# A change to a kernel

A Trainium2 kernel in raw Bass. Each change is traced through the code before it is run; then its result is given, and at the end why.

## The inputs

From the reference program:

~~~python
D_MODEL = 1024
BATCH = 1
SEQ = 512
DEPTH = 2
N_MIXERS = 2
EPS = 1e-6
NEG_INF = -1e30
HG_HEADS = 8
HG_DK = 128
HG_DV = D_MODEL // HG_HEADS
HG_CHUNK = 64
NSA_HEADS = 16
NSA_KV = 4
NSA_GROUP = NSA_HEADS // NSA_KV
NSA_HD = D_MODEL // NSA_HEADS
CMP_LEN = 32
CMP_STRIDE = 16
SEL_LEN = 64
SEL_TOPK = 16
WINDOW = 512
Q_BLOCK = 32
FORCED_SCORE = 1e4
D_FF = 2816
CONV_W = 3
DEPTH_2 = 1
D_MIX = D_MODEL
ATT_WIDTH = D_MIX // 2
POOL_WIDTH = D_MIX - ATT_WIDTH
HEAD_DIM = 64
N_HEADS = ATT_WIDTH // HEAD_DIM
IDX_HEADS = 4
IDX_DIM = 64
IDX_ROPE_DIM = 32
INDEX_TOPK = 256
POOL_WINDOWS = (2, 4, 8, 16)
N_POOL_GROUPS = len(POOL_WINDOWS)
POOL_CH = POOL_WIDTH // N_POOL_GROUPS
ROPE_THETA = 10000.0
NORM_EPS = 1e-6
Q_BLOCK_2 = 128
IN_SPLITS = (ATT_WIDTH, ATT_WIDTH, ATT_WIDTH, IDX_HEADS * IDX_DIM, IDX_DIM, IDX_HEADS, POOL_WIDTH)
IN_COLS = sum(IN_SPLITS)
_drawn_inputs = setup_inputs
def setup_inputs(seed=0):
    out = dict(first_inputs(seed))
    for name, value in second_inputs(seed + 1).items():
        if name != "x":
            out[name + "_2"] = value
    return out
def setup_inputs(seed=0):
    import zlib
    import numpy as np
    out = dict(_drawn_inputs(seed))
    spreads = {}
    factors = {'norm_mix': 4.153,
     'norm_ffn': 4.608,
     'hg_gnorm': 6.855,
     'nsa_cmp_pe': 4.018,
     'ffn_conv_b': 6.146,
     'ffn1_norm_2': 4.722,
     'mix_norm_2': 4.058,
     'q_norm_2': 8.0,
     'k_norm_2': 8.0,
     'ffn2_norm_2': 7.487,
     'pool_scale_2': 2.713}
    for name, (base, spread) in spreads.items():
        noise = np.random.default_rng([zlib.crc32(name.encode()), seed]).standard_normal(out[name].shape)
        drawn = base * np.exp(spread * noise) if base else spread * noise
        out[name] = __import__('jax').numpy.asarray(drawn.astype(out[name].dtype))
    for name, factor in factors.items():
        out[name] = (out[name] * factor).astype(out[name].dtype)
    return out
~~~

## The kernel

This version passes the check below. Parts that the changes do not touch are left out, as marked.

~~~python
import numpy as np
import concourse.bass as bass
import concourse.mybir as mybir
F32 = mybir.dt.float32
F32R = mybir.dt.float32r
I32 = mybir.dt.int32
ALU = mybir.AluOpType
ACT = mybir.ActivationFunctionType
AX = mybir.AxisListType
P = 128
S = 512
D = 1024
KD = D // P
TT = S // P
FF = 2816
KF = FF // P
EPS = 1e-6
NEG = -1e30
RAW = 4
SPL = 2
# ... lines 21 to 24 left out
class Engine:
    def __init__(self, prog, name, raw):
        self.prog, self.name, self.e = prog, name, raw
        self.sem = prog.nc.alloc_semaphore("done_" + name)
        self.n = 0
        self.seen = {}
    def did(self, instruction, name=None):
        instruction.then_inc(self.sem, 1)
        self.n += 1
        if name is not None:
            self.prog.events[name] = Event(self, self.n, self.prog.loop)
        return instruction
    def wait(self, *names):
        for name in names:
            self.prog.wait(self, name)
    def reach(self, sem, const, step=0):
        loop = self.prog.loop
        if loop is None or step == 0:
            if const > 0:
                self.e.wait_ge(sem, const)
        else:
            assert const > 0, const
            self.e.wait_ge(sem, loop["i"] * step + const)
            self.settle()
    def settle(self, always=False):
        if (always or self.name in ("scalar", "gpsimd")) and self.prog.loop is not None:
            self.e.sem_inc(self.prog.settled[self.name], 1)
class Program:
# ... lines 53 to 56 left out
        self.events = {}
# ... lines 58 to 65 left out
    def wait(self, eng, name):
        loop = self.loop
        ev = self.events.get(name)
        here = ev is not None and loop is not None and ev.loop is loop
        if not here:
            if ev is not None:
                const = ev.const
                if ev.loop is not None:
                    L = ev.loop
                    const += (L["count"] - 1) * L["per"][ev.eng.name]
                key = (ev.eng.name, None)
                if eng.seen.get(key, 0) < const:
                    eng.e.wait_ge(ev.eng.sem, const)
                    eng.seen[key] = const
            if loop is not None and name in loop["last"]:
                producer, k = loop["last"][name]
                src = next(x for x in self.engines if x.name == producer)
                self.wait_iter(eng, src, loop["base"][producer] + k - loop["per"][producer])
            return
        self.wait_iter(eng, ev.eng, ev.const)
# ... lines 86 to 98 left out
    def run_loop(self, name, count, body):
        base = {e.name: e.n for e in self.engines}
        per, last = self.per_loop.get(name, ({e.name: 0 for e in self.engines}, {}))
# ... lines 102 to 119 left out
    cols, at = [], {}
    def put(name, a):
        a = np.asarray(a, np.float32).reshape(P, -1)
        at[name] = (sum(c.shape[1] for c in cols), a.shape[1])
# ... lines 124 to 150 left out
class Kernel:
    def __init__(self, nc, io, const_at, per_loop):
        self.nc, self.io, self.const_at = nc, io, const_at
        self.pr = Program(nc, per_loop)
        self.v, self.a, self.g, self.p, self.s = self.pr.engines
        nc_alloc = nc.alloc_sbuf_tensor_at
        self.at = (nc.sbuf_base + 31) // 32 * 32
        self.used = 0
        def sb(name, shape, dt=F32, at=None):
            size = int(np.prod(shape[1:])) * 4
            if at is None:
                at = self.at
                self.at += (size + 31) // 32 * 32
            assert at + size <= nc.sbuf_usable_end, (name, at + size)
            return nc_alloc(name, shape, dt, offset=at)
        self.sb = sb
# ... lines 167 to 170 left out
        self.h_hi = sb("h_hi", [P, KD, S], F32R)
        self.h_lo = sb("h_lo", [P, KD, S], F32R)
# ... lines 173 to 180 left out
        self.small = sb("small", [P, 256])
        self.scr_at = self.at
        self.arena = self.at
        self.ps = nc.alloc_psum_tensor("ps", [P, 8, S], F32)
# ... lines 185 to 188 left out
        self.s_mm = sem("unit_multiplied")
# ... lines 190 to 194 left out
        self.U = 0
        self.US = 0
        self.M = 0
    def c(self, name):
        o, w = self.const_at[name]
        return self.const[:, o:o + w]
    def load_const(self, dst, src):
        self.nc.scalar.dma_start(dst, src).then_inc(self.s_const, 16)
        self.n_const += 16
    def load_unit(self, halves, k=0, step=0):
# ... lines 205 to 208 left out
        for dst, src in halves(self.w_raw[slot]):
            self.nc.sync.dma_start(dst, src).then_inc(self.s_raw[slot], 16)
    def split_unit(self, cols=1024, k=0, step=0, view=None):
# ... lines 212 to 214 left out
        raw, hi, lo = self.w_raw[u % RAW], self.w_hi[u % SPL], self.w_lo[u % SPL]
        pick = view or (lambda t: t[:, 0:cols])
        for e in (self.a, self.v):
            e.reach(self.s_raw[u % RAW], 32 * (u // RAW + 1), 32 * step // RAW)
            e.reach(self.s_mm, u + 1, step)
        self.nc.scalar.activation(pick(hi), pick(raw), ACT.Copy).then_inc(self.s_hi, 1)
# ... lines 221 to 231 stand in the diff
    def mod_unit(self, layer, part, kt, acc, k, step=0):
        m = self.M + k
        raw = self.m_raw[m % 2]
        if m >= 2:
            self.g.reach(self.s_mac, m - 1, step)
# ... lines 237 to 272 left out
    def feature_products(self, u, banks):
        def products(hi, lo):
# ... lines 275 to 283 left out
    def token_products(self, u, banks, width=512):
        def products(hi, lo):
# ... lines 286 to 295 left out
    def group(self, k, step, banks, pieces, kind="feature", width=512, next_width=None, extra=None):
        self.group_load(k, step, pieces)
        for u in range(4):
            self.p.wait(*([f"h{2 * u}", f"h{2 * u + 1}"]))
            if u == 0:
                self.p.wait(*[f"bank{b}" for b in banks])
# ... lines 302 to 310 left out
    def square_sum(self, kt, bank=7):
# ... lines 312 to 314 left out
        self.p.wait(f"sq{kt % 2}")
        if kt == 0:
            self.p.wait(f"bank{bank}")
# ... lines 318 to 323 stand in the diff
            self.square_sum(kt, bank)
        self.a.wait(f"sq_used{(KD - 1) % 2}")
        self.a.did(nc.scalar.activation(self.rstd[:, :], self.ps[:, bank, :], ACT.Ln, bias=self.eps,
                                        scale=1.0 / D), f"bank{bank}")
        self.a.wait(f"bank{bank}")
        self.a.did(nc.scalar.activation(self.rstd[:, :], self.rstd[:, :], ACT.Exp, scale=-0.5), "rstd")
# ... lines 330 to 357 stand in the diff
        nc.vector.sem_inc(self.s_lo, RAW)
        nc.tensor.sem_inc(self.s_mm, SPL)
        nc.vector.sem_inc(self.v.sem, 8); self.v.n = 8
# ... lines 361 to 367 left out
        at = {}
        def vec(tile, name, src, n):
            lo = sum(k for (t, k) in at.values() if t == tile)
# ... lines 371 to 386 left out
        self.conv = []
        for layer in range(2):
            w = vec(2 + layer, f"conv_w{layer}", io["ffn_conv_w"][layer].rearrange("w (k p) -> (w k) p", p=P), 3 * KF)
            bias = vec(2 + layer, f"conv_b{layer}", io["ffn_conv_b"][layer].rearrange("(k p) -> k p", p=P), KF)
            self.conv.append((w.rearrange("p (w k) -> p w k", w=3), bias))
        n_rows = [sum(k for (t, k) in at.values() if t == tile) for tile in range(4)]
        small = self.small
        self.eps, self.lb, self.oml = small[:, 0:1], small[:, 8:16], small[:, 16:24]
# ... lines 395 to 397 left out
        self.a.wait("eps")
        for tile, n in enumerate(n_rows):
            ins = nc.tensor.transpose(self.ps[:, 4 + tile, 0:n], rows[0:n, tile, :], self.c("ident")[0:n, 0:n])
# ... lines 401 to 406 left out
        for kt in range(KD):
# ... lines 408 to 424 left out
    def lower_bounds(self):
        nc, v, a = self.nc, self.v, self.a
        sc = self.small
        mx, e0, e1 = sc[:, 40:48], sc[:, 48:56], sc[:, 56:64]
        l0, l1 = self.lbp[:, 0, :], self.lbp[:, 1, :]
        v.did(nc.vector.tensor_tensor(mx, l0, l1, ALU.max), "lb_t"); v.wait("lb_t")
# ... lines 431 to 435 left out
        v.did(nc.vector.tensor_tensor(mx, e0, e1, ALU.add), "lb_t"); v.wait("lb_t")
        v.did(nc.vector.reciprocal(mx, mx), "lb_t"); v.wait("lb_t")
        v.did(nc.vector.tensor_tensor(self.lb, e0, mx, ALU.mult), "lb_t")
        v.did(nc.vector.tensor_tensor(self.oml, e1, mx, ALU.mult), "lb")
    def modulation_scales(self, layer):
        nc, v = self.nc, self.v
        for part, gain in ((1, "norm_mix"), (4, "norm_ffn")):
            if f"mod{layer}{part}" not in self.pr.events or f"ms{layer}{part}" in self.pr.events:
                continue
            dst = self.mod[:, layer, part, :]
# ... lines 446 to 452 left out
    def hgrn_in(self):
        nc, w = self.nc, self.io["hg_w_in"]
        self.proj = self.sb("proj", [P, 4 * KD, S], at=self.arena)
        def body(i):
            for gi in range(2):
                banks = range(4 * gi, 4 * gi + 4)
# ... lines 459 to 463 left out
                for e, n in ((self.a, 0), (self.v, 1), (self.a, 2), (self.v, 3)):
                    if n < 2:
                        self.group_done(e, 4 * gi + 3, 8)
                    dst = self.proj[:, bass.ds(i * 8 + gi * 4 + n, 1), :]
# ... lines 468 to 475 left out
    def hgrn_mix(self):
        nc, v, a, g, p = self.nc, self.v, self.a, self.g, self.p
        pr = self.proj
        at = [self.h_at]
# ... lines 480 to 491 left out
        a.wait("bank7"); v.wait("bank6")
# ... lines 493 to 501 left out
        a.wait("bank1", "bank3", "bank5")
# ... lines 503 to 521 left out
        def head(i):
# ... lines 523 to 529 left out
            p.wait("vs", "bank4")
            for c in range(TT):
                ins = nc.tensor.transpose(self.ps[:, 4, c * P:(c + 1) * P], vs[:, c * P:(c + 1) * P], self.c("ident"))
# ... lines 533 to 552 left out
            p.wait("kd", "bank5")
            for c in range(TT):
                ins = nc.tensor.transpose(self.ps[:, 5, c * P:(c + 1) * P], kd[:, c * P:(c + 1) * P], self.c("ident"))
# ... lines 556 to 558 left out
            for m in range(8):
# ... lines 560 to 591 left out
                mask = self.c2[f"level{m}"].bitcast(I32).unsqueeze(1).broadcast_to([P, TT, P])
                if m > 0:
                    v.wait("sc")
# ... lines 595 to 598 left out
            for c in range(3):
                p.wait("bank4", "bank5", "bank7")
                p.did(nc.tensor.matmul(self.ps[:, 7, 0:P], kdT[:, c * P:(c + 1) * P], vT[:, c * P:(c + 1) * P],
                                       start=True, stop=True), "st")
                v.wait("st")
# ... lines 604 to 611 left out
            p.wait("sc", "state_done", "qe", "bank6")
# ... lines 613 to 619 left out
            a.wait("o_done", "osum")
# ... lines 621 to 623 left out
            a.wait("osum", "oo")
# ... lines 625 to 641 left out
    def split_h(self, src, need):
# ... lines 643 to 645 left out
        for kt in range(KD):
            self.a.did(nc.scalar.activation(self.h_hi[:, kt, :], src(kt), ACT.Copy), f"hh{kt % 2}")
            self.v.wait(f"hh{kt % 2}")
            self.v.did(nc.vector.tensor_tensor(self.h_lo[:, kt, :], src(kt), self.h_hi[:, kt, :].bitcast(F32),
                                               ALU.subtract), f"h{kt}")
    def out_proj(self, w, gain, need, extra=None):
        nc = self.nc
        for gi in range(2):
            banks = range(4 * gi, 4 * gi + 4)
# ... lines 655 to 662 left out
    def add_to_x(self, kt, bank, gain):
        x = self.xT[:, kt, :]
        self.v.did(self.nc.vector.scalar_tensor_tensor(x, self.ps[:, bank, :], gain(kt), x, ALU.mult, ALU.add),
                   f"bank{bank}")
        self.pr.events[f"x{kt}"] = self.pr.events[f"bank{bank}"]
    def ffn(self, name, gate_w, up_w, down_w, gain, conv=None, need=(), extra=None, after_up=None):
        nc, v, a, p = self.nc, self.v, self.a, self.p
# ... lines 670 to 676 stand in the diff
                for half, w in enumerate((gate_w, up_w)):
                    yield (slice(0, 2), slice(half * 256, half * 256 + 256)), \
                        w[2 * u * P:(2 * u + 2) * P, cols].rearrange("(kk p) c -> p kk c", p=P)
# ... lines 680 to 724 stand in the diff
            self.M += 8 * (KF // 4)
        up_group(KF - 2, 0, 0, range(0, 4))
        self.U += 4
        def down_unit(kt, k, step, start, stop):
# ... lines 729 to 732 left out
            def products(hi, lo):
                for n in range(KD):
                    out = self.ps[:, n, :]
                    ht = hid_hi[:, bass.ds(kt, 1), :] if not isinstance(kt, int) else hid_hi[:, kt, :]
                    lt = hid_lo[:, bass.ds(kt, 1), :] if not isinstance(kt, int) else hid_lo[:, kt, :]
                    yield out, hi[:, n * P:(n + 1) * P], ht, start, False
# ... lines 739 to 745 stand in the diff
        p.wait("hid0", "hid1", *[f"bank{b}" for b in range(8)])
        for kt in range(2):
            down_unit(kt, 0, 0, kt == 0, False)
            self.U += 1
# ... lines 750 to 752 left out
        n = (KF - 2) // 4 - 1
        self.pr.run_loop(name + "_down", n, down_body)
        self.U += 4 * n
# ... lines 756 to 810 stand in the diff
    def nsa_weights(self):
        nc, io = self.nc, self.io
        self.w1 = self.sb("nsa_w1", [64, 2, 32, 64], at=self.arena + 74752)
        self.w2 = self.small[0:64, 64:192].rearrange("p (a b) -> p a b", a=2)
# ... lines 815 to 821 left out
    def nsa_in(self):
# ... lines 823 to 825 left out
        self.nk = self.sb("nsa_k", [64, 8, S], at=ar + 32768)
        self.nc_kv = self.sb("nsa_ckv", [64, 8, S], at=ar + 49152)
        self.nv = self.sb("nsa_v", [P, TT, S], at=ar + 65536)
        self.gate = self.sb("nsa_gate", [P, TT, 48], at=ar + 73728)
# ... lines 830 to 844 left out
        for gi, (kind, pieces, dsts) in enumerate(groups):
            banks = range(4 * (gi % 2), 4 * (gi % 2) + 4)
# ... lines 847 to 849 left out
            for n, b in enumerate(banks):
                if kind == "feature":
                    dst, tile = dsts[n]
# ... lines 853 to 862 left out
    def nsa_compress(self):
# ... lines 864 to 867 left out
        peT, bias = self.tmp("c_peT", [64, 64]), self.tmp("c_bias", [64, 2])
# ... lines 869 to 873 left out
        p.did(nc.tensor.transpose(self.ps[0:64, 0, 0:64], self.pe_rows[:, :], self.c("ident")[0:64, 0:64]), "peT")
# ... lines 875 to 891 left out
        p.wait("bank1", "bank2", "bank5", "bank6")
        ins = nc.tensor.matmul(self.ps[0:64, 5, 0:124], self.w2[:, 0, :], hs[:, 0, :, :], start=True, stop=True)
        p.did(ins, "kc_p")
        v.wait("kc_p", "kc0")
        v.did(nc.vector.tensor_copy(self.kc[:, :, 0:31], self.ps[0:64, 5, 0:124].rearrange("p (a b) -> p a b", a=4)), "bank5")
# ... lines 897 to 905 left out
    def nsa_mix(self):
        nc, v, a, p, g = self.nc, self.v, self.a, self.p, self.g
        at = [self.h_at]
# ... lines 909 to 914 left out
        for e in (a, v):
            e.wait("bank0", "bank4", "bank5", "bank6", "bank7")
        self.nsa_compress()
        at[0] = self.attention_scratch("n", at[0])
        qst = tmp("n_q", [64, 4, S])
        bs = [tmp(f"n_b{j}", [P, S]) for j in range(2)]
        o_tok = self.sb("o_tok", [P, TT, D], at=self.arena + 74752)
        base = self.arena + 49152
        spc, self_bc, pT, ot1 = (self.sb(f"n_x{i}", [P, S], at=base + i * 2048) for i in range(4))
        st = self.sb("n_stat", [P, 8, 16], at=base + 8192)
        cm, rc, fc = st[:, 0, :], st[:, 1, :], st[:, 2, :]
        mxs = self.sb("n_mx", [P, 8], at=base + 8192 + 512)
        rs = self.sb("n_rs", [P, 2, 4, 2], at=base + 8192 + 576)
# ... lines 928 to 935 stand in the diff
        def body(i):
            a.wait("qk0", "qk1", "cs")
            a.did(nc.scalar.activation(qst[:, :, :], self.nq[:, bass.ds(4 * i, 4), :], ACT.Copy), "qst")
            p.wait("qst", "bank6")
# ... lines 940 to 947 left out
            for j in range(4):
                dst = self_bc[:, :].rearrange("p (t j n) -> p t j n", t=TT, j=4)[:, :, j, :]
                v.did(nc.vector.tensor_scalar(dst, Cc.rearrange("p (t n) -> p t n", t=TT),
                                              slope[:, bass.ds(4 * i + j, 1)], None, ALU.mult), "bc")
            v.wait("bc", "cs")
            v.did(nc.vector.tensor_tensor(spc[:, :], self.ps[:, 6, :], self_bc[:, :], ALU.add), "bank6")
            v.wait("bank6")
# ... lines 955 to 972 left out
                ins = nc.tensor.transpose(self.ps[:, 7, t * P:(t + 1) * P], spc[:, t * P:(t + 1) * P], self.c("ident"))
            p.did(ins, "cT")
            a.wait("cT", "cv")
            a.did(nc.scalar.activation(pT[:, :], self.ps[:, 7, :], ACT.Copy), "bank7")
            p.wait("bank7", "bank6")
# ... lines 978 to 981 left out
            p.did(ins, "cv")
            v.wait("cv", "fc")
            for half in range(2):
                dst = o_tok[:, 2 * half:2 * half + 2, bass.ds(256 * i, 256)].rearrange("p t (j d) -> p t j d", j=4)
# ... lines 986 to 1031 stand in the diff
        for n in range(count):
            kt, b = first + n, n % 4
            self.p.wait(f"bank{b}")
            for t in range(TT):
                ins = nc.tensor.transpose(self.ps[:, b, t * P:(t + 1) * P], src[:, t, n * P:(n + 1) * P], self.c("ident"))
# ... lines 1037 to 1039 left out
            self.v.wait(f"hh{b}")
# ... lines 1041 to 1044 left out
        nc, io, at = self.nc, self.io, self.arena + 89344
# ... lines 1046 to 1053 left out
    def dsa_in(self):
# ... lines 1055 to 1057 left out
        self.tv = self.sb("dsa_v", [P, TT, S], at=ar + 16384)
        self.ti = self.sb("dsa_i", [P, TT, 324], at=ar + 24576)
        self.mask = self.sb("dsa_mask", [P, 10 * P], at=ar + 29760)
        self.qT = self.sb("dsa_qT", [64, 8, S], at=ar + 34880)
        self.kT = self.sb("dsa_kT", [64, 8, S], at=ar + 51264)
# ... lines 1063 to 1066 left out
        for gi, (kind, c0, width, dst) in enumerate(groups):
            banks = range(4 * (gi % 2), 4 * (gi % 2) + 4)
# ... lines 1069 to 1104 left out
    def dsa_mix(self):
# ... lines 1106 to 1118 left out
        off = [0, P, 3 * P, 6 * P]
# ... lines 1120 to 1122 left out
        for t in range(1, TT):
            w = (t + 1) * P
            m = self.mask[:, off[t]:off[t] + w]
            for h in range(4):
# ... lines 1127 to 1131 left out
                a.wait(f"is{j}", f"relu_used{j}")
# ... lines 1133 to 1145 left out
        for n, (x, dst, scale) in enumerate(((self.tq, self.qT, 0.125), (self.tk, self.kT, 1.0))):
# ... lines 1147 to 1170 left out
        for t in range(1, TT):
            w = (t + 1) * P
            m = self.mask[:, off[t]:off[t] + w]
            def rounds(i, m=m, t=t):
                v.wait("mr", f"sc{t}")
# ... lines 1176 to 1182 left out
            v.did(nc.vector.tensor_scalar(m, m, -3.2e38, NEG, ALU.is_gt, ALU.mult), "mask")
# ... lines 1184 to 1186 left out
        src = self.u
        for step in range(4):
            sh, dst = 1 << step, bufs[step % 2]
# ... lines 1190 to 1198 left out
            self.pr.events["pooled"] = self.pr.events[f"pooled{step}"]
            g.wait(f"pooled{step}")
            src = dst
        self.attention_scratch("d", hb)
# ... lines 1203 to 1241 stand in the diff
            p.wait(f"bank{b}")
            p.did(nc.tensor.matmul(self.ps[:, b, :], self.pool_w[:, n, :], self.u[:, n, :], start=True, stop=True), f"pw{n}")
            v.wait(f"pw{n}")
            v.did(nc.vector.tensor_scalar(self.u[:, n, :], self.ps[:, b, :], self.pool_scale[:, n:n + 1], None,
# ... lines 1246 to 1248 left out
            v.wait(f"hh{n}")
            v.did(nc.vector.tensor_tensor(self.h_lo[:, 4 + n, :], self.u[:, n, :], self.h_hi[:, 4 + n, :].bitcast(F32),
                                          ALU.subtract), f"h{4 + n}")
    def store_x(self):
        nc = self.nc
        ot = self.sb("out_tok", [P, TT, D], at=self.arena)
        out = self.io["out"].rearrange("b (t p) d -> p (b t) d", p=P)
        for t in range(TT):
            for half in range(2):
                b = (2 * t + half) % 8
                self.p.wait(f"bank{b}", *[f"x{n}" for n in range(KD)])
# ... lines 1260 to 1265 left out
                self.v.did(nc.vector.tensor_copy(ot[:, t, half * 512:(half + 1) * 512], self.ps[:, b, :]), "ot")
            self.s.wait("ot")
            nc.sync.dma_start(out[:, t:t + 1, :], ot[:, t:t + 1, :]).then_inc(self.s_out, 16)
# ... lines 1269 to 1351 left out
def kernel(**inputs):
# ... lines 1353 to 1355 left out
    small = const_at["ones"][0] + P
    arrays = {"const": np.ascontiguousarray(table[:, :small]), "const2": table}
    arrays.update({n: np.ascontiguousarray(a) for n, a in inputs.items()})
    def build(per_loop):
        nc = bacc.Bacc("TRN2", target_bir_lowering=False, num_devices=1)
        io = {}
        for n, a in arrays.items():
            io[n] = nc.dram_tensor("in_" + n, a.shape, mybir.dt.from_np(a.dtype), kind="ExternalInput").ap()
        io["out"] = nc.dram_tensor("out", _OUT, F32, kind="ExternalOutput").ap()
        return nc, program(nc, io, const_at, per_loop)
    _, counts = build({})
    nc, _ = build(counts)
    r = run_bass_kernel_spmd(nc, [{"in_" + n: a for n, a in arrays.items()}], core_ids=[0])
    return r.results[0]["out"]
~~~

## The check

Each version is built for the chip and then run in the instruction-level simulator with its race detector on. The run must end, and the outputs must be finite and agree with the reference within bounds. A version can fail by a data race, a semaphore race, a deadlock, NaN or inf, wrong values, a read of memory that it has not written, or a refusal by the build. The simulator fills memory that was never written with NaN and refuses most reads of bytes that still belong to an earlier tile. The race detector takes semaphore waits and drains, with what follows from them, as order. Queue order serves between TensorE's matmuls and transposes, except in the row-tile case below; on another engine it does not order a compute instruction's write after an earlier compute instruction's read, whatever the distance. It also counts as data races, when nothing orders them, two engines on one PSUM bank and 32-partition quadrant, reads included; two matmuls from different row tiles of one tiling mode into one bank and quadrant; and two Pool instructions in which different Q7 cores both read or both write the same 16 partitions, the cores being counted from each operand's start partition. A wait on an engine's compute instruction covers its earlier compute instructions. Most reads of SBUF or PSUM bytes last written under another tensor's name are refused, padding included.

## Change 1, to the kernel above

~~~diff
--- before.py
+++ after.py
@@ -221,11 +221,16 @@
         self.v.reach(self.s_hi, u + 1, step)
         self.nc.vector.tensor_tensor(pick(lo), pick(raw), pick(hi).bitcast(F32),
                                      ALU.subtract).then_inc(self.s_lo, 1)
-    def multiply_unit(self, products, k=0, step=0):
+    def multiply_unit(self, products, k=0, step=0, mark=None):
         u = self.U + k
         self.p.reach(self.s_lo, u + 1 + RAW, step)
         for out, lhsT, rhs, start, stop in products(self.w_hi[u % SPL], self.w_lo[u % SPL]):
             last = self.nc.tensor.matmul(out, lhsT, rhs, start=start, stop=stop)
+            if mark and stop and mark.get("left", 1):
+                self.p.did(last, f"sum{mark['n']}")
+                mark["n"] += 1
+                if mark["n"] == KD:
+                    last = self.nc.tensor.nop()
         last.then_inc(self.s_mm, 1)
     def group_done(self, eng, k, step=0):
         eng.reach(self.s_mm, self.U + k + 1 + SPL, step)
@@ -318,6 +323,8 @@
         ins = self.nc.tensor.matmul(self.ps[:, bank, :], self.c("ones"), sq[:, :],
                                     start=kt == 0, stop=kt == KD - 1)
         self.p.did(ins, f"sq_used{kt % 2}")
+    def warm_ln(self):
+        self.a.did(self.nc.scalar.activation(self.small[:, 2:3], self.eps, ACT.Ln))
     def norm(self, scale, bias, need, bank=7, into_x=False):
         nc = self.nc
         for kt in range(KD):
@@ -330,28 +337,30 @@
         self.a.wait(*need)
         self.v.wait("rstd", *need)
         for kt in range(KD):
-            t, full = self.nt[kt % 2], self.nh[kt % 2]
-            self.v.wait(f"normed{kt % 2}")
+            t = self.nt[kt % 4]
             if into_x:
                 self.v.did(nc.vector.scalar_tensor_tensor(self.xT[:, kt, :], self.xT[:, kt, :], scale(kt),
                                                           self.rstd[:, :], ALU.mult, ALU.mult), f"x{kt}")
                 continue
             self.v.did(nc.vector.scalar_tensor_tensor(t[:, :], self.xT[:, kt, :], scale(kt),
-                                                      self.rstd[:, :], ALU.mult, ALU.mult), f"nt{kt % 2}")
-            self.a.wait(f"nt{kt % 2}", f"h{kt}")
-            b = bias(kt) if bias else 0.0
-            self.a.did(nc.scalar.activation(full[:, :], t[:, :], ACT.Identity, bias=b) if bias else
-                       nc.scalar.activation(full[:, :], t[:, :], ACT.Copy), f"normed{kt % 2}")
-            self.a.wait(f"normed{kt % 2}")
-            self.a.did(nc.scalar.activation(self.h_hi[:, kt, :], full[:, :], ACT.Copy), f"hh{kt % 2}")
-            self.v.wait(f"hh{kt % 2}")
-            self.v.did(nc.vector.tensor_tensor(self.h_lo[:, kt, :], full[:, :],
-                                               self.h_hi[:, kt, :].bitcast(F32), ALU.subtract), f"h{kt}")
+                                                      self.rstd[:, :], ALU.mult, ALU.mult), f"nt{kt % 4}")
+            self.a.wait(f"nt{kt % 4}")
+            hi = self.h_hi[:, kt, :]
+            self.a.did(nc.scalar.activation(hi, t[:, :], ACT.Identity, bias=bias(kt)) if bias else
+                       nc.scalar.activation(hi, t[:, :], ACT.Copy), f"hh{kt % 2}")
+            if kt:
+                self.low_part(kt - 1, bias)
+        if not into_x:
+            self.low_part(KD - 1, bias)
+    def low_part(self, kt, bias):
+        nc, t, hi, lo = self.nc, self.nt[kt % 4], self.h_hi[:, kt, :].bitcast(F32), self.h_lo[:, kt, :]
+        self.v.wait(f"hh{kt % 2}")
+        self.v.did(nc.vector.scalar_tensor_tensor(lo, t[:, :], bias(kt), hi, ALU.add, ALU.subtract) if bias else
+                   nc.vector.tensor_tensor(lo, t[:, :], hi, ALU.subtract), f"h{kt}")
     def norm_scratch(self, base):
         n = next(self.names)
         self.sq = [self.sb(f"sq{n}_{i}", [P, S], at=base + i * 2048) for i in range(2)]
-        self.nt = [self.sb(f"nt{n}_{i}", [P, S], at=base + (2 + i) * 2048) for i in range(2)]
-        self.nh = [self.sb(f"nh{n}_{i}", [P, S], at=base + (4 + i) * 2048) for i in range(2)]
+        self.nt = [self.sb(f"nt{n}_{i}", [P, S], at=base + (2 + i) * 2048) for i in range(4)]
         self.rstd = self.sb(f"rstd{n}", [P, S], at=base + 6 * 2048)
     def start(self):
         nc, io = self.nc, self.io
@@ -670,7 +679,6 @@
         hid_hi = self.sb(f"hid_hi_{name}", [P, KF, S], F32R, at=self.arena)
         hid_lo = self.sb(f"hid_lo_{name}", [P, KF, S], F32R, at=self.arena + KF * 2048)
         cb = [self.sb(f"cb{j}_{name}", [P, S], at=self.arena + (2 * KF + j) * 2048) for j in range(2)]
-        hd = [self.sb(f"hd_{name}", [P, S], at=self.arena + (2 * KF + 2) * 2048)] * 2
         def up_group(f0, k, step, banks, ex=None):
             def pieces(u):
                 cols = bass.ds(f0 * P, 256) if not isinstance(f0, int) else slice(f0 * P, f0 * P + 256)
@@ -680,45 +688,47 @@
             self.group(k, step, banks, pieces, extra=ex)
             self.group_done(a, k + 3, step)
             self.group_done(v, k + 3, step)
+            def col(tb, f):
+                return tb[:, bass.ds(f, 1)] if not isinstance(f, int) else tb[:, f:f + 1]
+            def tile(tb, f):
+                return tb[:, bass.ds(f, 1), :] if not isinstance(f, int) else tb[:, f:f + 1, :]
+            gates = [self.ps[:, banks[j], :] for j in range(2)]
+            if conv:
+                wt, bias = conv
+                for j in range(2):
+                    v.wait(f"hid{j}")
+                    v.did(nc.vector.tensor_scalar(cb[j][:, :], gates[j], col(wt[:, 2, :], f0 + j),
+                                                  col(bias, f0 + j), ALU.mult, ALU.add), f"cv{j}")
+                for sh in (1, 2):
+                    for j in range(2):
+                        v.wait(f"cv{j}")
+                        v.did(nc.vector.scalar_tensor_tensor(
+                            cb[j][:, sh:S], gates[j][:, 0:S - sh], col(wt[:, 2 - sh, :], f0 + j),
+                            cb[j][:, sh:S], ALU.mult, ALU.add), f"cv{j}")
+                        self.pr.events[f"bank{banks[j]}"] = self.pr.events[f"cv{j}"]
             for j in range(2):
-                pa, pv = self.ps[:, banks[j], :], self.ps[:, banks[2 + j], :]
-                f = f0 + j
                 if conv:
-                    wt, bias = conv
-                    def tap(n):
-                        return wt[:, n, bass.ds(f, 1)] if not isinstance(f, int) else wt[:, n, f:f + 1]
-                    bc = bias[:, bass.ds(f, 1)] if not isinstance(f, int) else bias[:, f:f + 1]
-                    v.wait(f"hd{j}")
-                    v.did(nc.vector.tensor_scalar(cb[j][:, :], pa, tap(2), bc, ALU.mult, ALU.add), "cv")
-                    v.wait("cv")
-                    v.did(nc.vector.scalar_tensor_tensor(cb[j][:, 1:S], pa[:, 0:S - 1], tap(1), cb[j][:, 1:S],
-                                                         ALU.mult, ALU.add), "cv")
-                    v.wait("cv")
-                    v.did(nc.vector.scalar_tensor_tensor(cb[j][:, 2:S], pa[:, 0:S - 2], tap(0), cb[j][:, 2:S],
-                                                         ALU.mult, ALU.add), "cv")
-                    self.pr.events[f"bank{banks[j]}"] = self.pr.events["cv"]
-                    a.wait("cv")
+                    a.wait(f"cv{j}")
                     a.did(nc.scalar.activation(cb[j][:, :], cb[j][:, :], ACT.Silu), f"silu{j}")
                 else:
-                    a.wait(f"hd{j}")
-                    a.did(nc.scalar.activation(cb[j][:, :], pa, ACT.Silu), f"silu{j}")
+                    a.wait(f"hid{j}")
+                    a.did(nc.scalar.activation(cb[j][:, :], gates[j], ACT.Silu), f"silu{j}")
                     self.pr.events[f"bank{banks[j]}"] = self.pr.events[f"silu{j}"]
-                v.wait(f"silu{j}", f"hid{1 - j}")
-                v.did(nc.vector.tensor_tensor(hd[j][:, :], cb[j][:, :], pv, ALU.mult), f"hd{j}")
-                self.pr.events[f"bank{banks[2 + j]}"] = self.pr.events[f"hd{j}"]
-                dst_hi = hid_hi[:, bass.ds(f, 1), :] if not isinstance(f, int) else hid_hi[:, f:f + 1, :]
-                dst_lo = hid_lo[:, bass.ds(f, 1), :] if not isinstance(f, int) else hid_lo[:, f:f + 1, :]
-                src = hd[j][:, :].unsqueeze(1)
-                a.wait(f"hd{j}")
-                a.did(nc.scalar.activation(dst_hi, src, ACT.Copy), f"hid_hi{j}")
+            for j in range(2):
+                v.wait(f"silu{j}")
+                v.did(nc.vector.tensor_tensor(cb[j][:, :], cb[j][:, :], self.ps[:, banks[2 + j], :], ALU.mult),
+                      f"bank{banks[2 + j]}")
+                a.wait(f"bank{banks[2 + j]}")
+                a.did(nc.scalar.activation(tile(hid_hi, f0 + j), cb[j][:, :].unsqueeze(1), ACT.Copy), f"hid_hi{j}")
+            for j in range(2):
                 v.wait(f"hid_hi{j}")
-                v.did(nc.vector.tensor_tensor(dst_lo, src, dst_hi.bitcast(F32), ALU.subtract), f"hid{j}")
+                v.did(nc.vector.tensor_tensor(tile(hid_lo, f0 + j), cb[j][:, :].unsqueeze(1),
+                                              tile(hid_hi, f0 + j).bitcast(F32), ALU.subtract), f"hid{j}")
         def body(i):
             for gi in range(2):
                 up_group(4 * i + 2 * gi, 4 * gi, 8, range(4 * gi, 4 * gi + 4),
                          (lambda u, gi=gi: extra(i, 4 * gi + u)) if extra else None)
-        for n in ("hd0", "hd1"):
-            self.pr.events.pop(n, None)
+        self.forget("hid0", "hid1")
         self.pr.run_loop(name, KF // 4, body)
         self.U += 8 * (KF // 4)
         if extra:
@@ -739,7 +749,7 @@
                     yield out, hi[:, n * P:(n + 1) * P], lt, False, False
                     yield out, lo[:, n * P:(n + 1) * P], ht, False, stop
             self.load_unit(halves, k, step)
-            self.multiply_unit(products, k, step)
+            self.multiply_unit(products, k, step, mark={"n": 0} if stop else None)
             self.split_unit(k=k + 2, step=step)
         if after_up:
             after_up()
@@ -756,55 +766,67 @@
         for kt in range(4 * n + 2, KF):
             down_unit(kt, 0, 0, False, kt == KF - 1)
             self.U += 1
-        self.v.reach(self.s_mm, self.U + SPL)
+        self.warm_ln()
         self.v.wait(*need)
         for n in range(KD):
+            self.v.wait(f"sum{n}")
             self.add_to_x(n, n, gain)
     def finish_early(self):
         self.store_x()
         self.pr.learned["units"] = self.U
         return self.pr.learned
-    def attend(self, n, q, k, bias, values, out, mx, rs, first):
-        nc, v, a, p = self.nc, self.v, self.a, self.p
-        j = self.blk % 2
-        self.blk += 1
-        w = n * P
-        sc, prob, probT = self.at_s[j], self.at_p[j], self.at_t[j]
-        p.wait(f"bank{j}")
-        p.settle(True)
-        p.did(nc.tensor.matmul(self.ps[:, j, 0:w], q, k, start=True, stop=True), f"qk{j}")
-        v.wait(f"qk{j}", f"exp{j}")
-        v.settle(True)
-        v.did(nc.vector.tensor_tensor_reduce(sc[:, 0:w], self.ps[:, j, 0:w], bias, 1.0, -3e38,
-                                             ALU.add, ALU.max, mx), f"bank{j}")
-        v.wait(f"bank{j}")
-        v.did(nc.vector.tensor_scalar(mx, mx, -1.0, None, ALU.mult), f"mx{j}")
-        a.wait(f"mx{j}", f"pt{j}")
-        a.did(nc.scalar.activation(prob[:, 0:w], sc[:, 0:w], ACT.Exp, bias=mx, accum_out=rs), f"exp{j}")
-        p.wait(f"exp{j}", f"bank{2 + j}")
-        for s in range(n):
-            ins = nc.tensor.transpose(self.ps[:, 2 + j, s * P:(s + 1) * P], prob[:, s * P:(s + 1) * P],
-                                      self.c("ident"))
-        p.did(ins, f"pt{j}")
-        e = v if j else a
-        e.wait(f"pt{j}", f"pv{j}")
-        if j:
-            v.did(nc.vector.tensor_copy(probT[:, 0:w], self.ps[:, 2 + j, 0:w]), f"bank{2 + j}")
-        else:
-            a.did(nc.scalar.activation(probT[:, 0:w], self.ps[:, 2 + j, 0:w], ACT.Copy), f"bank{2 + j}")
-        pend = (n, probT, values, out, j, f"bank{2 + j}", first)
-        return pend
-    def attend_values(self, pend):
-        n, probT, values, out, j, ready, first = pend
-        self.p.wait(ready, *first)
-        for s in range(n):
-            ins = self.nc.tensor.matmul(out, probT[:, s * P:(s + 1) * P], values(s), start=s == 0, stop=s == n - 1)
-        self.p.did(ins, f"pv{j}")
     def attention_scratch(self, tag, at):
-        self.at_s = [self.sb(f"at_s{j}{tag}", [P, S], at=at + j * 2048) for j in range(2)]
-        self.at_p = [self.sb(f"at_p{j}{tag}", [P, S], at=at + (2 + j) * 2048) for j in range(2)]
+        self.at_s = [self.sb(f"at_s{j}{tag}", [P, S], at=at + j * 2048) for j in range(4)]
         self.at_t = [self.sb(f"at_t{j}{tag}", [P, S], at=at + (4 + j) * 2048) for j in range(2)]
         return at + 6 * 2048
+    def attend(self, blocks, mx):
+        nc, v, a, p = self.nc, self.v, self.a, self.p
+        def scores(m, B):
+            j, jp, w = m % 4, m % 2, B["n"] * P
+            sc, mxc = self.at_s[j][:, 0:w], mx[:, j:j + 1]
+            p.wait(f"sc_read{jp}", *B["ready"])
+            p.settle(True)
+            p.did(nc.tensor.matmul(self.ps[:, jp, 0:w], B["q"], B["k"], start=True, stop=True), f"qk{jp}")
+            B["after_q"]()
+            v.wait(f"qk{jp}", f"pt{j}", *B["bias_ready"])
+            v.settle(True)
+            v.did(nc.vector.tensor_tensor_reduce(sc, self.ps[:, jp, 0:w], B["bias"], 1.0, -3e38,
+                                                 ALU.add, ALU.max, mxc), f"sc_read{jp}")
+            v.wait(f"sc_read{jp}")
+            v.did(nc.vector.tensor_scalar(mxc, mxc, -1.0, None, ALU.mult), f"mx{j}")
+            a.wait(f"mx{j}")
+            a.did(nc.scalar.activation(sc, sc, ACT.Exp, bias=mxc, accum_out=B["rs"]), f"exp{j}")
+        def turn(m, B):
+            j, jp, w = m % 4, m % 2, B["n"] * P
+            p.wait(f"exp{j}", f"pt_read{jp}")
+            for s in range(B["n"]):
+                ins = nc.tensor.transpose(self.ps[:, 2 + jp, s * P:(s + 1) * P], self.at_s[j][:, s * P:(s + 1) * P],
+                                          self.c("ident"))
+            p.did(ins, f"pt{j}")
+            self.pr.events[f"ptb{jp}"] = self.pr.events[f"pt{j}"]
+            e = v if m % 3 == 0 else a
+            e.wait(f"pt{j}", f"pv{jp}")
+            dst, src = self.at_t[jp][:, 0:w], self.ps[:, 2 + jp, 0:w]
+            e.did(nc.vector.tensor_copy(dst, src) if e is v else nc.scalar.activation(dst, src, ACT.Copy),
+                  f"pt_read{jp}")
+        def values(m, B):
+            jp = m % 2
+            p.wait(f"pt_read{jp}", *B["out_ready"])
+            for s in range(B["n"]):
+                ins = nc.tensor.matmul(B["out"], self.at_t[jp][:, s * P:(s + 1) * P], B["v"](s),
+                                       start=s == 0, stop=s == B["n"] - 1)
+            p.did(ins, f"pv{jp}")
+            self.pr.events["pv"] = self.pr.events[f"pv{jp}"]
+            B["done"]()
+        for m in range(len(blocks) + 3):
+            if m < len(blocks):
+                blocks[m]["before"]()
+                scores(m, blocks[m])
+            if 0 <= m - 2 < len(blocks):
+                turn(m - 2, blocks[m - 2])
+            if m >= 3:
+                values(m - 3, blocks[m - 3])
+    ATTEND_EVENTS = [n + str(j) for n in ("pt", "ptb", "pt_read", "sc_read", "pv", "exp", "qk", "mx") for j in range(4)]
     def forget(self, *names):
         for n in names:
             self.pr.events.pop(n, None)
@@ -928,8 +950,7 @@
         fac = self.sb("n_fac", [P, 2, 4, 2], at=base + 8192 + 640)
         C, Cc, slope, ok = self.c2["dist"], self.c2["dist_c"], self.c2["slope"], self.c2["seen"]
         O = [4, 5]
-        self.blk = 0
-        self.forget("pt0", "pt1", "pv0", "pv1", "exp0", "exp1", "qk0", "qk1", "mx0", "mx1", "qst", "b_used0", "b_used1")
+        self.forget("qst", "b_used0", "b_used1", "osum", *self.ATTEND_EVENTS)
         for e in (a, v, p, g):
             for n in range(8):
                 e.wait(f"bank{n}")
@@ -986,46 +1007,51 @@
                 src = self.ps[:, 7 - half, :].rearrange("p (t j d) -> p t j d", t=2, j=4)
                 f = fc.rearrange("p (t j) -> p t j", t=TT)[:, 2 * half:2 * half + 2, :].unsqueeze(3).broadcast_to([P, 2, 4, 64])
                 v.did(nc.vector.tensor_tensor(dst, src, f, ALU.mult), f"bank{7 - half}")
-            pend = []
+            nothing = lambda: None
+            blocks = []
             for j in range(4):
                 jb = j % 2
-                v.wait(f"b_used{jb}")
-                v.did(nc.vector.tensor_scalar(bs[jb][:, :], C, slope[:, bass.ds(4 * i + j, 1)], None, ALU.mult), f"bias{jb}")
-                v.wait(f"bias{jb}")
+                def make_bias(j=j, jb=jb):
+                    v.wait(f"b_used{jb}")
+                    v.did(nc.vector.tensor_scalar(bs[jb][:, :], C, slope[:, bass.ds(4 * i + j, 1)], None,
+                                                  ALU.mult), f"bias{jb}")
+                def combine(j=j, jb=jb):
+                    v.wait("exp0", "exp1", "exp2", "exp3")
+                    v.did(nc.vector.reciprocal(fac[:, jb, :, :], rs[:, jb, :, :]), "fac")
+                    v.wait("fac")
+                    gj = self.gate[:, :, bass.ds(12 * i + 3 * j + 1, 2)]
+                    v.did(nc.vector.tensor_tensor(fac[:, jb, :, :], fac[:, jb, :, :], gj, ALU.mult), "fac")
+                    v.wait("fac", "pv")
+                    for br in range(2):
+                        src = self.ps[:, O[jb], :].rearrange("p (t b d) -> p t b d", t=TT, b=2)[:, :, br, :]
+                        f = fac[:, jb, :, br:br + 1].broadcast_to([P, TT, 64])
+                        t3 = ot1[:, br * 256:(br + 1) * 256].rearrange("p (t d) -> p t d", t=TT)
+                        v.did(nc.vector.tensor_tensor(t3, src, f, ALU.mult), f"ot{br}")
+                    self.pr.events[f"bank{O[jb]}"] = self.pr.events["ot1"]
+                    for br in range(2):
+                        t3 = ot1[:, br * 256:(br + 1) * 256].rearrange("p (t d) -> p t d", t=TT)
+                        o = o_tok[:, :, bass.ds(256 * i + 64 * j, 64)]
+                        v.wait(f"ot{br}", "bank6", "osum")
+                        v.did(nc.vector.tensor_tensor(o, o, t3, ALU.add), "osum")
                 for br in range(2):
                     for t in range(TT):
-                        m = t * 2 + br
-                        kT = self.nk[:, bass.ds(i + 4 * br, 1), 0:(t + 1) * P]
-                        item = self.attend(
-                            t + 1, qst[:, j, t * P:(t + 1) * P], kT, bs[jb][:, (3 - t) * P:S],
-                            lambda s, br=br: self.nv[:, s, bass.ds(64 * i + 256 * br, 64)],
-                            self.ps[:, O[jb], (t * 2 + br) * 64:(t * 2 + br) * 64 + 64],
-                            mxs[:, self.blk % 2:self.blk % 2 + 1], rs[:, jb, t, br:br + 1], (f"bank{O[jb]}",))
-                        pend.append(item)
-                        if len(pend) > 1:
-                            self.attend_values(pend.pop(0))
-                self.pr.events[f"b_used{jb}"] = self.pr.events[f"bank{(self.blk - 1) % 2}"]
-                self.attend_values(pend.pop(0))
-                v.wait("exp0", "exp1")
-                v.did(nc.vector.reciprocal(fac[:, jb, :, :], rs[:, jb, :, :]), "fac")
-                v.wait("fac")
-                gj = self.gate[:, :, bass.ds(12 * i + 3 * j + 1, 2)]
-                v.did(nc.vector.tensor_tensor(fac[:, jb, :, :], fac[:, jb, :, :], gj, ALU.mult), "fac")
-                v.wait("fac", "pv0", "pv1")
-                for br in range(2):
-                    src = self.ps[:, O[jb], :].rearrange("p (t b d) -> p t b d", t=TT, b=2)[:, :, br, :]
-                    f = fac[:, jb, :, br:br + 1].broadcast_to([P, TT, 64])
-                    t3 = ot1[:, br * 256:(br + 1) * 256].rearrange("p (t d) -> p t d", t=TT)
-                    v.did(nc.vector.tensor_tensor(t3, src, f, ALU.mult), f"ot{br}")
-                    self.pr.events[f"bank{O[jb]}"] = self.pr.events[f"ot{br}"]
-                    o = o_tok[:, :, bass.ds(256 * i + 64 * j, 64)]
-                    v.wait(f"ot{br}", "bank6")
-                    if br:
-                        v.wait("osum2")
-                    v.did(nc.vector.tensor_tensor(o, o, t3, ALU.add), "osum2")
+                        first, last = br == 0 and t == 0, br == 1 and t == TT - 1
+                        blocks.append(dict(
+                            n=t + 1, q=qst[:, j, t * P:(t + 1) * P],
+                            k=self.nk[:, bass.ds(i + 4 * br, 1), 0:(t + 1) * P],
+                            bias=bs[jb][:, (3 - t) * P:S], bias_ready=(f"bias{jb}",), ready=("qst",),
+                            v=lambda s, br=br: self.nv[:, s, bass.ds(64 * i + 256 * br, 64)],
+                            out=self.ps[:, O[jb], (t * 2 + br) * 64:(t * 2 + br) * 64 + 64],
+                            out_ready=(f"bank{O[jb]}",), rs=rs[:, jb, t, br:br + 1],
+                            before=make_bias if first else nothing,
+                            after_q=nothing,
+                            done=combine if last else nothing))
+            self.attend(blocks, mxs)
+            for jb in range(2):
+                self.pr.events[f"b_used{jb}"] = self.pr.events["osum"]
         self.pr.run_loop("nsa_heads", 4, body)
         for e in (a, v, p):
-            e.wait("osum2", "qst", "pv0", "pv1")
+            e.wait("osum", "qst", "pv")
         self.token_to_h(o_tok, 0, KD)
     def token_to_h(self, src, first, count):
         nc = self.nc
@@ -1203,39 +1229,41 @@
         qst = [self.sb(f"d_q{j}", [64, S], at=hb + 12288 + j * 2048) for j in range(2)]
         o_tok = self.sb("d_o", [P, TT, S], at=self.arena)
         st = self.sb("d_st", [P, 32], at=self.arena + 8192)
-        mxs, rs, fac = st[:, 0:2], st[:, 8:16].rearrange("p (j t) -> p j t", j=2), \
+        mxs, rs, fac = st[:, 0:4], st[:, 8:16].rearrange("p (j t) -> p j t", j=2), \
             st[:, 16:24].rearrange("p (j t) -> p j t", j=2)
-        self.blk = 0
-        self.forget("pt0", "pt1", "pv0", "pv1", "exp0", "exp1", "qk0", "qk1", "mx0", "mx1", "qst0", "qst1")
+        self.forget("q_used0", "q_used1", *self.ATTEND_EVENTS)
         for e in (a, v, p):
             e.wait("mask", "rot", "heads", "pooled", "relu_used0", "relu_used1", *[f"bank{n}" for n in range(8)])
         def body(i):
-            pend = []
+            nothing = lambda: None
+            blocks = []
             for j in range(2):
                 a.wait(f"q_used{j}")
                 a.did(nc.scalar.activation(qst[j][:, :].unsqueeze(1), self.qT[:, bass.ds(2 * i + j, 1), :], ACT.Copy), f"qst{j}")
-                p.wait(f"qst{j}")
+                def combine(j=j):
+                    v.wait("exp0", "exp1", "exp2", "exp3")
+                    v.did(nc.vector.reciprocal(fac[:, j, :], rs[:, j, :]), "fac")
+                    v.wait("fac", "pv")
+                    v.did(nc.vector.tensor_tensor(o_tok[:, :, bass.ds(128 * i + 64 * j, 64)],
+                                                  self.ps[:, 4 + j, 0:256].rearrange("p (t d) -> p t d", t=TT),
+                                                  fac[:, j, :].unsqueeze(2).broadcast_to([P, TT, 64]), ALU.mult),
+                          f"bank{4 + j}")
+                def used(j=j):
+                    self.pr.events[f"q_used{j}"] = p.prog.events[f"qk{1}"]
                 for t in range(TT):
-                    item = self.attend(
-                        t + 1, qst[j][:, t * P:(t + 1) * P], self.kT[:, bass.ds(2 * i + j, 1), 0:(t + 1) * P],
-                        self.mask[:, off[t]:off[t] + (t + 1) * P],
-                        lambda s, j=j: self.tv[:, s, bass.ds(128 * i + 64 * j, 64)],
-                        self.ps[:, 4 + j, t * 64:t * 64 + 64], mxs[:, self.blk % 2:self.blk % 2 + 1],
-                        rs[:, j, t:t + 1], (f"bank{4 + j}",))
-                    pend.append(item)
-                    if len(pend) > 1:
-                        self.attend_values(pend.pop(0))
-                self.pr.events[f"q_used{j}"] = self.pr.events[f"qk{(self.blk - 1) % 2}"]
-                self.attend_values(pend.pop(0))
-                v.wait("exp0", "exp1")
-                v.did(nc.vector.reciprocal(fac[:, j, :], rs[:, j, :]), "fac")
-                v.wait("fac", "pv0", "pv1")
-                v.did(nc.vector.tensor_tensor(o_tok[:, :, bass.ds(128 * i + 64 * j, 64)],
-                                              self.ps[:, 4 + j, 0:256].rearrange("p (t d) -> p t d", t=TT),
-                                              fac[:, j, :].unsqueeze(2).broadcast_to([P, TT, 64]), ALU.mult), f"bank{4 + j}")
+                    blocks.append(dict(
+                        n=t + 1, q=qst[j][:, t * P:(t + 1) * P],
+                        k=self.kT[:, bass.ds(2 * i + j, 1), 0:(t + 1) * P],
+                        bias=self.mask[:, off[t]:off[t] + (t + 1) * P], bias_ready=(), ready=(f"qst{j}",),
+                        v=lambda s, j=j: self.tv[:, s, bass.ds(128 * i + 64 * j, 64)],
+                        out=self.ps[:, 4 + j, t * 64:t * 64 + 64], out_ready=(f"bank{4 + j}",),
+                        rs=rs[:, j, t:t + 1], before=nothing,
+                        after_q=used if t == TT - 1 else nothing,
+                        done=combine if t == TT - 1 else nothing))
+            self.attend(blocks, mxs)
         self.pr.run_loop("dsa_heads", 4, body)
         for e in (a, v, p):
-            e.wait("bank4", "bank5", "qst0", "qst1", "pv0", "pv1")
+            e.wait("bank4", "bank5", "qst0", "qst1", "pv")
         self.token_to_h(o_tok, 0, 4)
         for n in range(4):
             b = 4 + n
~~~

### Trace

1. The hunks, in order.
 - `multiply_unit`: `mark`; a `sum{n}` count on the PE semaphore for each stopping matmul, and a `nop` carrying the `s_mm` increment.
 - `warm_ln`: an Ln from `small[:,0:1]` into `small[:,2:3]`.
 - `norm`/`low_part`/`norm_scratch`: four `nt` tiles, no `nh`, hi written straight to `h_hi`.
 - `ffn` up: no `hd`; `cb[0..1]` updated in place; taps interleaved.
 - `ffn` down: per-bank waits on `sum{n}`.
 - `attend`: a three-stage pipeline; `at_s` x4, `at_t` x2, banks 0-3, `mx` x4.
 - NSA and DSA loops: lists of 32 and 8 blocks; `combine`, `q_used`, `b_used`, `osum`.

2. `mark`. The caller passes `{"n": 0}` only when `stop`; that dict is truthy and `get("left", 1)` is 1. In unit kt=21, `products` yields three matmuls per bank, of which only the third has stop. The third of bank 0 becomes `sum0`, and so on to `sum7`. At n=8 `last` becomes the nop. The increment therefore goes once to `s_mm` for the unit, so later `U`-based counts hold. Other units have `stop` False, so `mark` is None. The numbers agree.

3. Can the nop release `w_hi` too early? `split_unit(k=k+2)` waits `s_mm` >= u+3 and then overwrites `w_hi[u%2]`. The Trainium skill's PSUM page warns that a nop's increment is not a completion signal on silicon. The check is stated otherwise: queue order serves between TensorE instructions, and a wait on an engine's compute instruction covers its earlier compute instructions. The eight `sum` matmuls and the nop sit on that queue in order. Under the check's rule this closes, though it is the weakest construct in the diff.

4. `add_to_x(n, n, gain)` reads bank n after `sum{n}`, while PE may still write bank n+1. The banks are distinct, and nothing after `sum{n}` in that unit touches bank n. Closed.

5. `warm_ln` reads `eps`, for which ScalarE ran `a.wait("eps")` at start. Column 2 lies outside printed `eps` (0:1), `lb` (8:16) and `oml` (16:24); columns 1 to 7 are otherwise not shown. Nothing printed reads column 2.

6. `norm` with four tiles. The VectorE order is nt0, nt1, low0, nt2, low1, nt3, low2, nt4. Does nt4 overwrite tile 0 while low0 still reads it, given that VectorE queue order gives no cover? Before nt4 VectorE ran low2, which waits `hh0`, the ScalarE write for kt=2. That write waited `nt2`, issued after low0, so it covers low0. The same chain covers kt=7 against low3 through hh of kt=5. The ScalarE read of tile 0 is covered by the wait for `hh0` in low0. Safe.

7. The dropped `a.wait(f"h{kt}")`: could ScalarE overwrite `h_hi` while an older VectorE subtract reads it? ScalarE waits `nt{kt%4}`, a later VectorE instruction than any old `h{kt}`. Closed. `hh{kt%2}` read in `low_part(kt-1)` is still kt-1's event, since only kt's parity was replaced. The value is (t+bias)-hi, which matches hi from Identity with the same bias. The first nt writes follow `rstd`, a ScalarE event behind `sq_used`, so earlier PE and ScalarE work is covered. Whether left-out code uses `nh` is not shown.

8. `ffn` up with conv. `v.wait("hid{j}")` precedes the overwrite of `cb[j]`; `hid{j}` itself followed `hid_hi{j}`, the ScalarE reader. Taps: sh=1 uses `wt[:,1]`, sh=2 uses `wt[:,0]`, each behind `cv{j}`. Shapes are 511 and 510 columns on both sides. Bank events end on the sh=2 tap, the last reader. Silu waits `cv{j}`; the product waits `silu{j}`; the hi copy waits the product; lo waits `hid_hi{j}`. Without conv, ScalarE waits `hid{j}`, which covers lo and the copy. Gate and up banks differ, so ScalarE and VectorE never share one. Down waits `hid0` and `hid1`, covering all VectorE subtracts and through them the hi copies.

9. `attend`, `at_s`. Step 0: scores(0) goes to bank 0, tile 0. Step 2: scores(2), turn(0). Step 3: turn(1), values(0). Step 4: scores(4) reuses tile 0 after `pt0`, which is turn(0). turn(0) waited `exp0`, so the in-place Exp and its read of `mx[:,0]` are done too. Middle, step 18: scores(18) uses tile 2 and waits turn(14), emitted at step 16. Last, step 34: values(31). The next trip's scores(0) waits the carried `pt0` of block 28. Every wait names something emitted earlier, so no cycle forms.

10. Banks. Bank jp is rewritten after `sc_read{jp}` of m-2. Bank 2+jp is rewritten after `pt_read{jp}` of turn(m-2), whichever engine made that copy. `at_t[jp]` is rewritten after `pv{jp}`: turn(m) runs at step m+2, values(m-2) at step m+1. Mixed engines for `m % 3` share one event name, and each event records its own engine. Holds.

11. NSA `combine` of head j runs after values(8j+7), at step 8j+10. `exp3` is then block 8j+7 and `pv` is that block's matmul. `rs[jb]` is next written at block 8j+16, whose Exp waits a later VectorE `mx`. The output bank is reused behind `ot1`, which follows ot0 on VectorE. `osum` waits itself for the read-add-write of `o_tok`, and `bank6` covers both compressed writes. `forget` drops the older `osum`.

12. `bs[0]` at j=2: `b_used0` is set only at trip end, so it does not cover block 7's bias read in this trip. Is that a race on VectorE? Before make_bias at step 16, block 15 ran `v.wait("sc_read1")` on VectorE's own count, which covers block 7. Closed by that wait. The `ot1` rewrite is similarly covered by `v.wait("fac", "pv")`, fac being newer than the previous head's adds.

13. `bank0` to `bank3` events are no longer updated by attend, and `token_to_h` waits on those. Are readers still open? PE waits `osum` (NSA) or `bank5` (DSA), covering every VectorE read, and PE already waited each ScalarE `pt_read` in values. ScalarE and VectorE wait `pv`, so their writes into the scratch bytes follow PE's reads.

14. DSA: `used` runs at t=3, m=3 or 7, both odd, so `qk1` is the right event. combine(0) at step 6 has `exp3` = block 3. `mxs` columns 0:4 do not reach `rs` at 8:16. Sound.

15. Weighing: no printed access stands unordered. The riskiest new access is the rewrite of `w_hi` after the nop's increment, closed by the check's TensorE queue rule together with "covers its earlier ones". Next is the `nt` reuse, closed by `self.v.wait(f"hh{kt % 2}")`. The forecast is a pass, with leftover risk in the nop and in unseen uses of `nh`.

Verdict before the run: it passes the check (chance of passing: 80 in 100).

### Result

The version failed with a semaphore race.

~~~text
SemaphoreRace: PE (I-4082) increments semaphore 115:unit_multiplied from 107 to 108 and is not ordered after Activation (I-4051)'s wait for it >= 107, which can be met by PE (I-4046) (incremented it to 107) and also by this update: on hardware the wait may pass after either.
~~~

## Trying a fix

Unit u raises `s_mm` to u + 1 + SPL, so the update to 108 belongs to unit 105 and that to 107 to unit 104. `down_unit` for unit 104 calls `split_unit(k=k + 2, step=step)`, where ScalarE waits for 104 + 2 + 1 = 107. I-4046 is unit 104's last matmul. I-4082 is most likely the new `last = self.nc.tensor.nop()` of the stopping unit, kt = 21. A nop runs on the sequencer and does not await matmul completion, so its increment is ordered neither after the wait nor after I-4046's increment. Step 3 wrongly closed this with queue order. The repair tried here puts the increment back on a matmul. The eighth stopping matmul already ends the unit, so it can carry `s_mm` instead of `sum7`, and VectorE can wait for that count before bank 7.

~~~diff
--- before.py
+++ after.py
@@ -227,9 +227,7 @@
         for out, lhsT, rhs, start, stop in products(self.w_hi[u % SPL], self.w_lo[u % SPL]):
             last = self.nc.tensor.matmul(out, lhsT, rhs, start=start, stop=stop)
-            if mark and stop and mark.get("left", 1):
+            if mark and stop and mark["n"] < KD - 1:
                 self.p.did(last, f"sum{mark['n']}")
                 mark["n"] += 1
-                if mark["n"] == KD:
-                    last = self.nc.tensor.nop()
         last.then_inc(self.s_mm, 1)
     def group_done(self, eng, k, step=0):
@@ -770,5 +768,8 @@
         self.v.wait(*need)
         for n in range(KD):
-            self.v.wait(f"sum{n}")
+            if n < KD - 1:
+                self.v.wait(f"sum{n}")
+            else:
+                self.v.reach(self.s_mm, self.U + SPL)
             self.add_to_x(n, n, gain)
     def finish_early(self):
~~~

Every `s_mm` increment after the start then rests on a matmul, and matmuls complete in order, so 108 follows 107. `sum0` to `sum6` still release banks 0 to 6 early, and bank 7 waits for `self.U + SPL`, the count the old code used. Each matmul carries one increment and `p.n` counts only the seven marked ones. The patch adds little risk; the larger one is a fault in the new attention pipeline or an unseen use of `nh`, which this early stop may have hidden. Chance of passing: 80 in 100.

The patched version passed the check.

The run confirms that putting the increment back on a matmul removes the race, and no second fault showed; the patched version was not run on a chip. It cures the fault and keeps the early release of banks 0 to 6; bank 7 still waits on the same matmul, now through `s_mm`. The forecast's "Each matmul carries one increment" is false: of the matmuls in the weight units, only the seven marked in a stopping unit and each unit's last one carry any. The pass does not test the other hunks singly.

## Why change 1 failed

The rule comes from the Trainium skill's PSUM page: a trailing nop waits only until earlier instructions are dispatched, so its increment can fire while a matmul is in flight. Where the increments add 1 each, as these two do, an increment that a wait did not count is safe only when it is ordered after that wait or after the increments the wait counted.

Before the change, `last.then_inc(self.s_mm, 1)` always sat on the unit's last matmul, and matmuls complete in program order. Unit 105's own PE wait on `s_lo`, `u + 1 + RAW` = 110, gives the nop no such order: split 105 meets it after needing only 106 on `s_mm`.

A chip could be harmed (not run): split 106 could overwrite `w_hi[0]` and `w_lo[0]` while unit 104 still uses them. Split 107, which waits for 108, could likewise overwrite `w_hi[1]` and `w_lo[1]` while unit 105 still uses them.

The trace in hindsight. Step 3 stood at the right place and closed it wrongly. It cited the page's nop warning, then set it aside with "Under the check's rule this closes". It assumed that queue order between TensorE instructions also fixes when a nop's semaphore increment lands, and that a wait met by the nop covers the matmuls before it. A nop is not an engine instruction, and the check names semaphore races separately.

The code showed the gap. The split of unit 106, which unit 104 calls, waits for 107, just below the nop's 108, while the PE wait ahead of the nop in `multiply_unit` leads back only to a wait for 106. Writing those numbers down would have shown that the nop could satisfy the split's wait early.

Step 2's "The numbers agree" is right in count but says nothing of completion. Step 15 repeated the false closure, though it ranked this as the riskiest access.

To carry over. When an increment moves from a matmul to a trailing TensorE nop, treat it as able to land before earlier matmuls complete, and check every wait that it could help to meet: one for an earlier value, and one for its own value that is meant to show those matmuls complete.
